# A change to a kernel

A Trainium2 kernel in raw Bass. Each change is traced through the code before it is run; then its result is given, and at the end why.

## The inputs

From the reference program:

~~~python
D_MODEL = 1024
BATCH = 1
SEQ = 256
DEPTH = 1
HEAD_DIM = 64
A_Q_HEADS = D_MODEL // HEAD_DIM
A_KV_HEADS = A_Q_HEADS // 4
A_HALF_WINDOW = 128
B_GROUPS = ((128, 1), (512, 4), (2048, 16))
B_HEADS_PER_GROUP = 4
B_N_HEADS = B_HEADS_PER_GROUP * len(B_GROUPS)
TOTAL_BIAS_HEADS = A_Q_HEADS + B_N_HEADS
N_BUCKETS = 32
MAX_DISTANCE = 1024
N_EXPERTS = 32
TOP_K = 4
D_FF = D_MODEL
SWIGLU_LIMIT = 7.0
SWIGLU_ALPHA = 1.702
EPS = 1e-5
NEG_INF = -1e30
A_Q_W = A_Q_HEADS * HEAD_DIM
A_KV_W = A_KV_HEADS * HEAD_DIM
B_QKV_W = B_N_HEADS * HEAD_DIM
B_OUT_W = B_HEADS_PER_GROUP * HEAD_DIM
IN_WIDTHS = (A_Q_W, A_KV_W, A_KV_W, B_QKV_W, B_QKV_W, B_QKV_W, D_MODEL, D_MODEL)
IN_WIDTH = sum(IN_WIDTHS)
kernel_name = "hybrid_gated_window_dilated_attn_moe"
_drawn_inputs = setup_inputs
def setup_inputs(seed: int = 0) -> dict:
    key = jax.random.key(seed)
    ks = jax.random.split(key, 20)
    nrm = jax.random.normal
    f32 = jnp.float32
    Ly = DEPTH
    return {
        "x": nrm(ks[0], (BATCH, SEQ, D_MODEL), f32),
        "norm_mix": 1.0 + 0.02 * nrm(ks[1], (Ly, D_MODEL), f32),
        "w_in": nrm(ks[2], (Ly, D_MODEL, IN_WIDTH), f32) * D_MODEL ** -0.5,
        "b_in": 0.02 * nrm(ks[3], (Ly, IN_WIDTH), f32),
        "sinks": 0.5 * nrm(ks[4], (Ly, A_Q_HEADS), f32),
        "rel_bias": 0.2 * nrm(ks[5], (N_BUCKETS, TOTAL_BIAS_HEADS), f32),
        "w_branch_a": nrm(ks[6], (Ly, A_Q_W, D_MODEL), f32) * A_Q_W ** -0.5,
        "w_branch_b": nrm(ks[7], (Ly, B_OUT_W, D_MODEL), f32) * B_OUT_W ** -0.5,
        "w_out": nrm(ks[8], (Ly, D_MODEL, D_MODEL), f32) * D_MODEL ** -0.5,
        "norm_ffn": 1.0 + 0.02 * nrm(ks[9], (Ly, D_MODEL), f32),
        "router_w": nrm(ks[10], (Ly, D_MODEL, N_EXPERTS), f32) * D_MODEL ** -0.5,
        "router_b": 0.01 * nrm(ks[11], (Ly, N_EXPERTS), f32),
        "w_gate": nrm(ks[12], (Ly, N_EXPERTS, D_MODEL, D_FF), f32) * D_MODEL ** -0.5,
        "b_gate": 0.01 * nrm(ks[13], (Ly, N_EXPERTS, D_FF), f32),
        "w_up": nrm(ks[14], (Ly, N_EXPERTS, D_MODEL, D_FF), f32) * D_MODEL ** -0.5,
        "b_up": 0.01 * nrm(ks[15], (Ly, N_EXPERTS, D_FF), f32),
        "w_down": nrm(ks[16], (Ly, N_EXPERTS, D_FF, D_MODEL), f32) * D_FF ** -0.5,
        "b_down": 0.01 * nrm(ks[17], (Ly, N_EXPERTS, D_MODEL), f32),
        "norm_final": 1.0 + 0.02 * nrm(ks[18], (D_MODEL,), f32),
    }
def setup_inputs(seed=0):
    import zlib
    import numpy as np
    out = dict(_drawn_inputs(seed))
    spreads = {}
    factors = {'sinks': 64.0,
     'b_gate': 25.131,
     'b_up': 36.86,
     'b_down': 24.117,
     'norm_final': 24.43,
     'norm_mix': 2.826,
     'router_b': 4.802}
    for name, (base, spread) in spreads.items():
        noise = np.random.default_rng([zlib.crc32(name.encode()), seed]).standard_normal(out[name].shape)
        drawn = base * np.exp(spread * noise) if base else spread * noise
        out[name] = __import__('jax').numpy.asarray(drawn.astype(out[name].dtype))
    for name, factor in factors.items():
        out[name] = (out[name] * factor).astype(out[name].dtype)
    return out
~~~

## The kernel

This version passes the check below. Parts that the changes do not touch are left out, as marked.

~~~python
from contextlib import ExitStack
import numpy as np
import concourse.bass as bass
from concourse import mybir
F32 = mybir.dt.float32
F32R = mybir.dt.float32r
I32 = mybir.dt.int32
ALU = mybir.AluOpType
ACT = mybir.ActivationFunctionType
AX = mybir.AxisListType
P = 128
BANK = 512
S, D = 256, 1024
TT = S // P
KC = D // P
DH = 64
QA, KVA = 16, 4
HB, NG = 4, 3
DILATION = (1, 4, 16)
B_HALF = 64
# ... lines 21 to 26 stand in the diff
FAR = 1000.0
LIMIT, ALPHA, EPS, NEG = 7.0, 1.702, 1e-5, -1e30
SCALE = DH ** -0.5
T_QA, T_KA, T_VA, T_QB, T_KB, T_VB, T_GA, T_GB, T_END = np.cumsum(
    [0, QA * DH, KVA * DH, KVA * DH, HB * NG * DH, HB * NG * DH, HB * NG * DH, D, D]) // P
IN_WIDTH = int(T_END) * P
SLOT = 2 * D
PIECE = SLOT // KC
_QA, _KA, _VA, _QB, _KB, _VB, _GA, _GB, _WB = (int(t) * P // PIECE for t in (
    T_QA, T_KA, T_VA, T_QB, T_KB, T_VB, T_GA, T_GB, T_END))
ORDER = [*range(_QB, _GA), *range(_KA, _QB), *range(_QA, _KA), *range(_GA, _WB)]
Q_B, K_B, V_B, K_A, V_A, Q_A, GATE_A, GATE_B, W_B = *(ORDER.index(p) for p in (_QB, _KB, _VB, _KA, _VA, _QA, _GA, _GB)), _WB
W_A = W_B + 1
W_OUT = W_A + D // PIECE
N_PIECES = W_OUT + D // PIECE
RAW, SPLIT = 3, 3
# ... lines 43 to 53 left out
MATRICES = [(e, j) for e in range(E - 2) for j in range(3)] + [
# ... lines 55 to 60 left out
def t5_buckets(rel):
    half = BUCKETS // 2
# ... lines 63 to 66 left out
def constants():
# ... lines 68 to 73 left out
    onehot = (t5_buckets(rel)[None, :] == np.arange(BUCKETS)[:, None]).astype(np.float32)
    mask = np.zeros((NU, 2 * S), np.float32)
    mask[:QA, np.abs(rel) > A_HALF] = NEG
    for g, d in enumerate(DILATION):
        mask[QA + g * HB:QA + (g + 1) * HB, (rel % d != 0) | (np.abs(rel) > B_HALF * d)] = NEG
    return {"square": square, "onehot": onehot, "mask": mask}
def build(nc, io, out, scratch):
    def chunk(k):
        return slice(k * P, (k + 1) * P)
# ... lines 83 to 88 left out
    def of_chunks(o, half):
        return o.rearrange("p (i c) -> p i c", c=KC)[:, :, half * HALF:(half + 1) * HALF]
    B_PAIRS = 2 * NG
    N_PAIRS = B_PAIRS + QA // 2
    FIRST_SLOT = K_A
# ... lines 94 to 99 stand in the diff
        return NG * (j + 1) if j < 2 else B_PAIRS + j - 1
    def mixed_chunk(j):
        return KC + j if j < 2 else j - 2
    N_GATE = W_B - GATE_A
    ctx = ExitStack()
    def sem(name):
        return ctx.enter_context(nc.semaphore(name))
    def area(at):
        here = [at]
# ... lines 109 to 113 left out
    with ctx:
        psum = ctx.enter_context(nc.psum_tensor("psum", [P, 8 * BANK], F32))
        def bank(i, n=1):
            return psum[:, i * BANK:(i + n) * BANK]
# ... lines 118 to 131 left out
        qbT = place("qbT", [P, HB * NG // 2, S])
        kbT = place("kbT", [P, HB * NG // 2, S])
        vb = place("vb", [P, TT, HB * NG * DH])
        qaT = place("qaT", [P, QA // 2, S])
        kaT = place("kaT", [P, KVA, S])
        va = place("va", [P, TT, KVA * DH])
# ... lines 138 to 140 left out
        windows = place("windows", [P, 2, 2, 3 * P])
        PROBS = 4
        probs = place("probs", [P, PROBS, 2, 2, S])
        probsT = place("probsT", [P, 2, 2, TT, S])
        zeros = probsT[:, 0, 0, 0, 0:P]
# ... lines 146 to 151 left out
        columns = place("columns", [P, int(T_END) + KC])
# ... lines 153 to 166 left out
        total = place("total", [P, NG, 4])
# ... lines 168 to 176 left out
        router_bias = place("router_bias", [P, E])
        gain_ffn = place("gain_ffn", [P, KC])
        hidden_ahead = place("hidden_ahead", [P, KC, CAP])
        eps = place("eps", [P, 1])
        once = place("once", [P, 1])
# ... lines 182 to 190 stand in the diff
        mixA_lo = place("mixA_lo", [P, KC, S], F32R)
        here[0] += D * 4
        at_gu_rows = here[0]
        gu_rows = place("gu_rows", [2 * E, D])
        here[0] += D * 4
# ... lines 196 to 229 left out
        squares = [nc.alloc_sbuf_tensor_at(f"squares{i}", [P, D], F32, offset=at) for i, at in enumerate((at_down_bias, at_xT))]
# ... lines 231 to 241 left out
        ident_in, square_in, rows_in, table_in, gu_rows_in, sinks_in = (sem(n) for n in (
            "ident_in", "square_in", "rows_in", "table_in", "gu_rows_in", "sinks_in"))
# ... lines 244 to 253 left out
        h_done, columns_up, columns_done, table_up, table_done = (sem(n) for n in (
            "h_done", "columns_up", "columns_done", "table_up", "table_done"))
# ... lines 256 to 258 left out
        window_in = [sem(f"window_in{i}") for i in range(2)]
# ... lines 260 to 263 left out
        turned_up, turned_copied, weighed = (sem(n) for n in ("turned_up", "turned_copied", "weighed"))
        gates_done, mix_hi_done, mix_lo_done, branch_b_up, branch_b_done = (sem(n) for n in (
            "gates_done", "mix_hi_done", "mix_lo_done", "branch_b_up", "branch_b_done"))
# ... lines 267 to 292 left out
        def is_value(p):
            return V_B <= p < K_A or p == V_A
# ... lines 295 to 300 left out
        def by_parts(m):
            e, kind = MATRICES[m]
            return e in BY_PARTS and kind < 2
# ... lines 304 to 307 left out
        def released(m, part):
            kind = MATRICES[m][1]
            of_expert = 2 * part + 2 if kind < 2 else part + 1
            if m < TAIL:
                return m // 3 * LOADS + (0 if kind < 2 else 2 * PARTS) + of_expert
            return TAIL // 3 * LOADS + (0, 0, 2 * PARTS, 2 * PARTS, 4 * PARTS, 5 * PARTS)[m - TAIL] + of_expert
        PROJ, SCORE, TURN, PV = (0, 1), (2, 3), (4, 5), (6, 7)
        BRANCH_B, BRANCH_A = (2, 3, 1, 0), (2, 3)
        GU_BIAS, COLUMNS, TABLE = 4, 6, 7
        FIRST_BANKS = ((0, 6), (1, 7))
        def proj_out(p, k):
            if p < len(FIRST_BANKS):
                return bank(FIRST_BANKS[p][k])[:, 0:S]
            return bank(PROJ[p % 2])[:, k * S:(k + 1) * S]
        TABLE_PIECE = 2
# ... lines 323 to 333 stand in the diff
                if p >= RAW:
                    sp.wait_ge(*split(p - RAW))
                dst = raw[:, raw_place(p), :]
                if p < W_B:
                    src = io["w_in"][0].rearrange("(c p) n -> p c n", p=P)[:, :, ORDER[p] * PIECE:(ORDER[p] + 1) * PIECE]
                elif p == W_B:
                    src = io["w_branch_b"][0].rearrange("(c p) n -> p c n", p=P)
                elif p < W_OUT:
                    n0 = (p - W_A) * PIECE
                    src = io["w_branch_a"][0].rearrange("(c p) n -> p c n", p=P)[:, :, n0:n0 + PIECE]
                else:
                    src = io["w_out"][0].rearrange("(q c p) n -> q p c n", c=2, p=P)[p - W_OUT]
                sp.dma_start(dst.rearrange("p (c n) -> p c n", c=src.shape[1]), src).then_inc(raw_in[p % RAW], 16)
            for tt in range(TT):
                sp.dma_start(x_sb[:, tt, :], io["x"][0, tt * P:(tt + 1) * P, :]).then_inc(x_in[tt], 16)
            for half in range(2):
                r = slice(half * KC // 2, (half + 1) * KC // 2)
                sp.dma_start(raw[:, raw_place(0), :].rearrange("p (c n) -> p c n", c=KC)[:, r, :],
                             io["w_in"][0].rearrange("(c p) n -> p c n", p=P)[:, r, ORDER[0] * PIECE:(ORDER[0] + 1) * PIECE]
                             ).then_inc(first_in[half], 16)
            load_piece(1)
            sp.dma_start(square[:, 1:, :], io["square"].rearrange("p (k n) -> p k n", k=4)[:, 1:, :]).then_inc(square_in, 16)
# ... lines 356 to 362 stand in the diff
                [P, KVA * DH])).then_inc(sinks_in, 16)
            sp.dma_start(value_bias[:, KVA * DH:], io["b_in"][:, int(T_VB) * P:int(T_GA) * P].to_broadcast(
                [P, HB * NG * DH])).then_inc(sinks_in, 16)
            weights_of = [io[name][0].rearrange("e (p c) n -> e p c n", c=KC) for name in ("w_gate", "w_up", "w_down")]
            def load(m, c0, c1, signal):
                e, kind = MATRICES[m]
                sp.dma_start(ring[m % RING][:, c0:c1, :].rearrange("p c n -> p (c n)"),
                             weights_of[kind][e][:, c0:c1, :].rearrange("p c n -> p (c n)")).then_inc(signal, 16)
            def load_half(m, part):
                load(m, part * HALF, (part + 1) * HALF, place_in[m % RING])
            def load_rest(before, first):
                def free(m, part):
                    sp.wait_ge(used, before + released(m - RING, part))
                steps = 0
                for c0, c1 in zip(OPENING, OPENING[1:]):
                    if c1 % HALF and first:
                        steps += 1
                        sp.wait_ge(first_used, steps)
# ... lines 381 to 403 left out
                for m in range(3 * RING, TAIL):
# ... lines 405 to 407 left out
                    elif MATRICES[m][1] == 0:
# ... lines 409 to 440 left out
            sp.wait_ge(piece_up, W_B)
            load_half(0, 1)
            load_piece(N_PIECES - 4)
            sp.wait_ge(weighed, N_PAIRS)
# ... lines 445 to 447 left out
            sp.wait_ge(piece_up, W_OUT)
            load_half(3, 1)
            sp.wait_ge(sum_done, W_OUT - W_A)
            load_half(1, 0)
            sp.wait_ge(*split(N_PIECES - 2))
            load_half(4, 0)
            sp.wait_ge(piece_up, W_OUT + 2)
            load_split_place(N_PIECES - 3)
            sp.wait_ge(piece_up, W_OUT + 3)
            load_split_place(N_PIECES - 2)
            sp.wait_ge(x2_up, 2 * TT)
            load_split_place(N_PIECES - 1)
            sp.wait_ge(*split(N_PIECES - 1))
            sp.wait_ge(h2_left, TT)
            sp.wait_ge(h2_right, TT)
            load_half(4, 1)
            sp.wait_ge(sumsq_done, TT + 1)
            sp.dma_start(down_bias[:, :], io["b_down"][0]).then_inc(down_bias_in, 16)
            load_rest(0, True)
            sp.wait_ge(passes_done, 1)
            n = sp.value_load(further[0:1, 0:1], min_val=0, max_val=PASSES - 1)
            with sp.If(n > 0):
                with sp.Fori(1, n + 1) as p:
                    for m in range(RING):
                        last = max(range(m, len(MATRICES), RING))
                        sp.wait_ge(used, p * PASS_LOADS + (released(last, PARTS - 1) - PASS_LOADS))
# ... lines 474 to 476 left out
            sp.wait_ge(used, n * PASS_LOADS + (PASS_LOADS - LOADS))
            sp.dma_start(gain_final, io["norm_final"].unsqueeze(0).to_broadcast([P, D])).then_inc(gain_in, 16)
            for tt in range(TT):
                for half in range(2):
                    cols = slice(half * BANK, (half + 1) * BANK)
                    sp.wait_ge(result_done, 2 * tt + half + 1)
                    sp.dma_start(out[0, tt * P:(tt + 1) * P, cols], result[:, tt, cols]).then_inc(y_out, 16)
            sp.wait_ge(y_out, 2 * 16 * TT)
        @block.gpsimd
        def _(pool):
            for half in range(2):
                r = slice(half * SLOT // 2, (half + 1) * SLOT // 2)
                pool.wait_ge(first_hi, half + 1)
                nc.gpsimd.tensor_tensor(piece_lo[:, 0, r], raw[:, raw_place(0), r], piece_hi[:, 0, r].bitcast(F32),
                                        ALU.subtract).then_inc(first_lo, 1)
            pool.wait_ge(table_out, 16)
# ... lines 493 to 500 stand in the diff
            def root_of_sum(at, later=0):
                squared[0] += 1
                act.wait_ge(sumsq_done, squared[0] + later * TT)
                nc.scalar.activation(stats[:, at:at + 1], stats[:, at:at + 1], ACT.Sqrt, bias=eps[:, :],
                                     scale=1.0 / D).then_inc(root_done, 1)
            def split_hi(p):
# ... lines 507 to 511 left out
                nc.scalar.copy(piece_hi[:, p % SPLIT, :], raw[:, raw_place(p), :]).then_inc(hi_done, 1)
            def load_table(i, function):
                nc.scalar.activation(unused[:, i:i + 1], one[:, :], function)
            act.dma_start(ident, io["square"][:, 0:P]).then_inc(ident_in, 16)
            bias_rows = io["b_in"][0].rearrange("(t n) -> t n", n=P)
            for r in (slice(0, 32), slice(32, int(T_END))):
                act.dma_start(rows[r, :], bias_rows[r, :]).then_inc(rows_in, 16)
            act.dma_start(rows[int(T_END):, :], io["norm_mix"][0].rearrange("(t n) -> t n", n=P)).then_inc(rows_in, 16)
# ... lines 520 to 527 left out
            for c in range(KC):
# ... lines 529 to 531 left out
                nc.scalar.activation(hT_hi[:, c, :], bank(2 + c // 2)[:, (c % 2) * S:(c % 2 + 1) * S], ACT.Copy,
                                     scale=columns[:, g:g + 1]).then_inc(hT_hi_done, 1)
            for p in range(1, SPLIT):
                split_hi(p)
            def copy_piece(p):
                act.wait_ge(piece_up, p + 1)
                for k in range(2):
                    src = proj_out(p, k)
                    t = 2 * ORDER[p] + k
                    if p == K_A:
                        g = 2 * (t - int(T_KA))
                        for half in range(2):
                            r = slice(half * DH, (half + 1) * DH)
# ... lines 545 to 554 stand in the diff
            def exps(w):
                act.wait_ge(logits_done, w + 1)
# ... lines 557 to 563 stand in the diff
                    v = more[:, w - NG + 1:w + 1, :]
                    last = nc.scalar.activation(v, v, ACT.Exp)
                elif w >= B_PAIRS:
                    v = more[:, w, :]
                    last = nc.scalar.activation(v, v, ACT.Exp)
                last.then_inc(exps_done, 1)
            def copy_turned(w):
                if w >= 2:
# ... lines 572 to 582 stand in the diff
                v = gates[:, i].rearrange("p f s -> p (f s)")
                nc.scalar.activation(v, v, ACT.Sigmoid).then_inc(gates_done, 1)
            for p in range(W_B + 1):
                slot_no = p - FIRST_SLOT
                if p == TABLE_PIECE + 2:
                    act.wait_ge(table_done, 1)
                    act.dma_start(scratch, table).then_inc(table_out, 16)
# ... lines 590 to 599 left out
                if slot_no + 2 == N_PAIRS - 1:
                    act.wait_ge(scores_up, N_PAIRS)
                    for j, name in enumerate(("b_gate", "b_up")):
                        act.dma_start(gu_rows[j * E:(j + 1) * E, :], io[name][0]).then_inc(gu_rows_in, 16)
                    act.dma_start(router_bias[:, :], io["router_b"].to_broadcast([P, E])).then_inc(moe_in, 16)
                    act.dma_start(gain_ffn[:, :], io["norm_ffn"][0].rearrange("(p c) -> p c", c=KC)).then_inc(moe_in, 16)
# ... lines 606 to 613 left out
            act.dma_start(router[:, :, :], io["router_w"][0].rearrange("(p c) e -> p c e", c=KC)).then_inc(moe_in, 16)
            act.wait_ge(gu_bias_up, 1)
            nc.scalar.copy(gu_bias[:, :, :, :].rearrange("p e c j -> p (c j) e"),
                           bank(GU_BIAS).rearrange("p (k e) -> p k e", e=E)).then_inc(gu_bias_done, 1)
            split_hi(W_B + SPLIT)
            for m in range(W_OUT - W_A):
                act.wait_ge(sum_done, m + 1)
                nc.scalar.copy(mergedT_hi[:, 2 * m:2 * m + 2, :].rearrange("p c s -> p (c s)"),
# ... lines 622 to 625 left out
            for tt in range(TT):
# ... lines 627 to 631 left out
                nc.scalar.copy(h2T[tt][:, 0:KC // 2, :], bank(2 * tt).rearrange("p (c s) -> p c s", s=P)).then_inc(h2T_left, 1)
                root_of_sum(8 + tt)
            for tt in range(TT):
                act.wait_ge(shift_done, tt + 1)
                nc.scalar.activation(weights[:, tt, :], logits[:, tt, :], ACT.Exp,
                                     bias=few[:, tt:tt + 1]).then_inc(exp_done, 1)
            def copy_gathered(pair, to=xT):
                for k in range(KC):
# ... lines 640 to 643 left out
                    at = k % (KC // 2) * 2 * CAP
                    last = nc.scalar.activation(to[:, k, :], bank(DOWN if k < KC // 2 else GATHER)[:, at:at + 2 * CAP],
# ... lines 646 to 652 left out
            with act.Fori(0, n_passes) as p:
# ... lines 654 to 658 left out
                def copy_left(it):
                    act.wait_ge(gu_half, it + 1)
                    nc.scalar.copy(gu[:, 0:BANK].rearrange("p (c i) -> p i c", c=HALF), every(bank(GU))).then_inc(gu_left, 1)
                def sigmoids(it):
                    for half in range(2):
                        f = slice(half * KC // 2, (half + 1) * KC // 2)
                        act.wait_ge(gate_done, 2 * it + half + 1)
                        nc.scalar.activation(sig[:, f, :], gate_c[:, f, :], ACT.Sigmoid, scale=ALPHA).then_inc(sig_done, 1)
                def expert(pair, odd, gathered=None, to=xT):
# ... lines 668 to 674 left out
                    nc.scalar.copy(y_half[:, :], bank(DOWN)).then_inc(y_copied, 1)
# ... lines 676 to 691 left out
                nc.scalar.copy(y_half[:, :], bank(DOWN)).then_inc(y_copied, 1)
# ... lines 693 to 702 left out
        def _(pe):
            mm, tr = nc.tensor.matmul, nc.tensor.transpose
            def mm3(o, a_hi, a_lo, b_hi, b_lo, first, last, **more):
                mm(o, a_hi, b_hi, start=first, stop=False, **more)
                mm(o, a_hi, b_lo, start=False, stop=False, **more)
                return mm(o, a_lo, b_hi, start=False, stop=last, **more)
            pe.wait_ge(zeros_done, 1)
            for _ in range(WARM):
                mm(bank(TABLE)[:, 0:P], zeros, zeros, start=True, stop=True)
# ... lines 712 to 723 left out
            def project(p):
# ... lines 725 to 733 left out
                hi = piece_hi[:, p % SPLIT, :].rearrange("p (c n) -> p c n", c=KC)
                lo = piece_lo[:, p % SPLIT, :].rearrange("p (c n) -> p c n", c=KC)
                values = is_value(p)
                if p < len(FIRST_BANKS):
                    def term(w, x, first, last, w_done=None, x_done=None):
                        for c in range(KC):
# ... lines 740 to 743 left out
                            for k in range(2):
                                done = mm(proj_out(p, k), w[:, c, k * P:(k + 1) * P], x[:, c, :],
                                          start=first and c == 0, stop=last and c == KC - 1)
                        return done
                    if p == 0:
                        term(hi, hT_hi, True, False, first_hi, hT_hi_done)
                        term(hi, hT_lo, False, False, None, hT_lo_done)
                        term(lo, hT_hi, False, True, first_lo).then_inc(piece_up, 1)
                    else:
                        pe.wait_ge(hi_done, 1)
                        term(hi, hT_hi, True, False)
                        term(hi, hT_lo, False, False)
                        pe.wait_ge(*split(1))
                        term(lo, hT_hi, False, True).then_inc(piece_up, 1)
                    return
                for k in range(2):
                    o = bank(PROJ[p % 2])[:, k * S:(k + 1) * S]
# ... lines 761 to 766 stand in the diff
                last.then_inc(piece_up, 1)
            def scores(w):
                t = tile_of(w)
                if w == 0:
                    pe.wait_ge(qkv_copied, V_B)
                if w == B_PAIRS:
                    pe.wait_ge(keys_done, 1)
                if w >= B_PAIRS:
                    done = Q_A + (w - B_PAIRS) // 2 + 1
                    pe.wait_ge(qkv_copied, done - n_values(done))
                if w >= 1:
                    pe.wait_ge(logits_done, w)
                for iq in range(2):
# ... lines 780 to 786 stand in the diff
                pe.wait_ge(norm_done, w + 1)
# ... lines 788 to 794 stand in the diff
                    last.then_inc(turned_up, 1)
            def weigh(w):
                pe.wait_ge(turned_copied, 2 * w + 2)
                pe.wait_ge(values_copied, n_values(K_A) if w < B_PAIRS else n_values(GATE_A))
                j = w // NG if w < B_PAIRS else w - B_PAIRS + 2
                if j >= 2:
                    pe.wait_ge(mix_lo_done, j - 1)
                first, final = (w % NG == 0, w % NG == NG - 1) if w < B_PAIRS else (True, True)
                for jt in range(TT):
                    for i in range(2):
                        if w < B_PAIRS:
                            col = (w % NG * HB + w // NG * 2 + i) * DH
                            values = vb[:, jt, col:col + DH]
# ... lines 808 to 814 stand in the diff
            for p in range(1, W_B):
                project(p)
                if p == TABLE_PIECE:
                    pe.wait_ge(table_in, 48)
                    pe.wait_ge(qkv_copied, len(FIRST_BANKS))
                    mm(bank(TABLE)[0:NU, :], rel_sb, onehot, start=True, stop=True).then_inc(table_up, 1)
# ... lines 821 to 831 left out
            hi, lo = parts(W_B, 2)
            pe.wait_ge(mix_lo_done, 2)
            def branch_b(k):
                if k >= 2:
                    pe.wait_ge(gate_copied, N_GATE)
                for f in (2 * k, 2 * k + 1):
                    for c in range(2):
                        o = bank(BRANCH_B[k])[:, f % 2 * S:(f % 2 + 1) * S]
                        r = slice(f * P, (f + 1) * P)
                        last = mm3(o, hi[:, c, r], lo[:, c, r], mixB_hi[:, c, :], mixB_lo[:, c, :], c == 0, c == 1)
# ... lines 842 to 849 left out
            for m in range(W_OUT - W_A):
                hi, lo = parts(W_A + m, KC)
# ... lines 852 to 855 left out
                for k in range(2):
                    r = slice(k * P, (k + 1) * P)
                    for c in range(KC):
                        if m == 0 and k == 0:
                            pe.wait_ge(mix_lo_done, 2 + c + 1)
                        last = mm3(bank(BRANCH_A[m % 2])[:, k * S:(k + 1) * S], hi[:, c, r], lo[:, c, r],
                                   mixA_hi[:, c, :], mixA_lo[:, c, :], c == 0, c == KC - 1)
                last.then_inc(piece_up, 1)
                if m == 0:
                    pe.wait_ge(gu_rows_in, 32)
                    pe.wait_ge(turned_copied, 2 * N_PAIRS)
# ... lines 867 to 869 left out
            def turn_tokens(tt):
                pe.wait_ge(h2_left, tt + 1)
                pe.wait_ge(h2_right, tt + 1)
                for c in range(KC):
                    last = tr(bank(2 * tt + c // 4)[:, (c % 4) * P:(c % 4 + 1) * P], h2[:, tt, chunk(c)], ident)
                    if c % 4 == 3:
                        last.then_inc(h2T_up, 1)
            def route(tt, within=None):
                for c in range(KC):
# ... lines 879 to 882 left out
                    last = mm(bank(LOGITS[tt])[:, 0:E], h2T[tt][:, c, :], router[:, c, :], start=c == 0, stop=c == KC - 1)
                last.then_inc(logits_up, 1)
            pe.wait_ge(gu_bias_done, 1)
            for m in range(N_PIECES - W_OUT):
                hi, lo = parts(W_OUT + m, 2)
                pe.wait_ge(merged_lo_done, m + 1)
                for tt in range(TT):
                    for k in range(2):
# ... lines 891 to 893 left out
                        r = slice(tt * P, (tt + 1) * P)
                        for nb in range(2):
                            cols = slice(nb * BANK, (nb + 1) * BANK)
                            last = mm3(bank(Y + 2 * tt + nb), mergedT_hi[:, c, r], mergedT_lo[:, c, r],
                                       hi[:, k, cols], lo[:, k, cols], c == 0, False, skip_group_check=True)
# ... lines 899 to 906 left out
            def gather_first(tt, half):
                for c in range(half * KC // 2, (half + 1) * KC // 2):
                    at = c % (KC // 2) * 2 * CAP
# ... lines 910 to 912 left out
            def rank_first():
                pe.wait_ge(chosen_done, 1)
                mm(bank(RANKS[0])[:, 0:E], tri, chosen[:, 0, :], start=True, stop=True).then_inc(rank_up, 1)
# ... lines 916 to 928 left out
            mm(bank(RANKS[1])[:, 0:E], tri, at_edge[:, 1, :], start=False, stop=True).then_inc(rank_up, 1)
            pe.wait_ge(chosen_done, 2)
            mm(bank(COUNT)[:, 0:E], ones, chosen[:, 0, :], start=True, stop=False)
            mm(bank(COUNT)[:, 0:E], ones, chosen[:, 1, :], start=False, stop=True).then_inc(count_up, 1)
# ... lines 933 to 1021 left out
            def step(p, e, m0, first=False, bias=False):
                it = p * E + e
                odd = m0 // 3 % 2
                pair = p * PAIRS + (e - odd) // 2
                gathers = pair + 1 if odd else None
                if e >= 2 * LATE - 2:
                    gathers = pair + 1 + odd if e < 2 * LATE else None
                gate_up(p, it, odd, pair, m0, it, gathers, first,
                        xT_late if e // 2 == LATE else xT)
                turn_gate_up(it, 0)
                if first:
                    return_tokens(1, 0)
                else:
                    y_taken(it)
                    add_to_tokens(0)
                turn_gate_up(it, 1)
                if first:
                    return_tokens(1, 1)
                else:
                    add_to_tokens(1)
                if bias:
                    add_down_bias(p)
                if first:
                    pe.wait_ge(weightT_done, p + 1)
                def before_chunk(k):
                    if k == 0 and gathers is not None:
                        pe.wait_ge(xT_half, gathers + 1)
                    if k == KC - 2:
                        if gathers is not None:
                            pe.wait_ge(xT_done, gathers + 1)
                        turn_spread(it)
                down = arrived(p, m0 + 2)
                for h in range(PARTS):
                    pe.wait_ge(hidden_done, 2 * it + 2 * h // PARTS + 1)
                    down_part(bank(DOWN), h, down, hidden, before_chunk)
# ... lines 1057 to 1093 left out
            with pe.Fori(0, n_passes) as p:
                for e in range(HEAD):
                    step(p, e, 3 * e, first=e == 0)
                for e in range(HEAD, E - 2):
                    step(p, e, 3 * e, bias=e == BIAS_EXPERT)
# ... lines 1099 to 1104 left out
        def _(dve):
            v = nc.vector
            done = [0]
            def step(ins):
                done[0] += 1
                ins.then_inc(vec, 1)
                dve.wait_ge(vec, done[0])
            def inverse_rms(at, n):
                dve.wait_ge(root_done, n)
                step(v.reciprocal(stats[:, at:at + 1], stats[:, at:at + 1]))
            def split_lo(p):
# ... lines 1116 to 1118 left out
                v.tensor_tensor(piece_lo[:, p % SPLIT, :], raw[:, raw_place(p), :],
                                piece_hi[:, p % SPLIT, :].bitcast(F32), ALU.subtract).then_inc(lo_done, 1)
# ... lines 1121 to 1128 left out
            for t0, t1, scale in ((T_QA, T_KA, SCALE), (T_KA, T_QB, 1.0), (T_QB, T_KB, SCALE), (T_KB, T_END + KC, 1.0)):
                r = slice(int(t0), int(t1))
                last = v.tensor_scalar(columns[:, r], bank(COLUMNS)[:, r], scale, None, ALU.mult)
            last.then_inc(columns_done, 1)
            for half in range(2):
                r = slice(half * SLOT // 2, (half + 1) * SLOT // 2)
                dve.wait_ge(first_in[half], 16)
                v.tensor_copy(piece_hi[:, 0, r], raw[:, raw_place(0), r]).then_inc(first_hi, 1)
            for c in range(KC):
                dve.wait_ge(hT_hi_done, 2 * (c // 2) + 2)
                g = int(T_END) + c
                v.scalar_tensor_tensor(hT_lo[:, c, :], bank(2 + c // 2)[:, (c % 2) * S:(c % 2 + 1) * S],
                                       columns[:, g:g + 1], hT_hi[:, c, :].bitcast(F32), ALU.mult,
                                       ALU.subtract).then_inc(hT_lo_done, 1)
            def copy_gates(p):
                dve.wait_ge(piece_up, p + 1)
                for k in range(2):
                    t = 2 * ORDER[p] + k
                    f = t - int(T_GA)
                    last = v.tensor_scalar(gates[:, f // KC, f % KC, :], bank(PROJ[p % 2])[:, k * S:(k + 1) * S],
                                           columns[:, t:t + 1], None, ALU.add)
                last.then_inc(gate_copied, 1)
            def logits_of(w):
                if w >= PROBS:
                    dve.wait_ge(turned_up, 2 * (w - PROBS) + 2)
                dve.wait_ge(window_in[w % 2], 16 * (w // 2 + 1))
                dve.wait_ge(scores_up, w + 1)
                head = heads_of(w)
                for i in range(2):
# ... lines 1158 to 1165 stand in the diff
                    sk = sinks[:, head:head + 2].unsqueeze(2).to_broadcast([P, 2, 2])
                    v.tensor_tensor(more[:, w, :].rearrange("p (i q) -> p i q", i=2), sk,
                                    minus_peak[:, w, :].rearrange("p (i q) -> p i q", i=2), ALU.add).then_inc(logits_done, 1)
                elif w % NG == NG - 1:
                    step(last)
                    own = slice(w - NG + 1, w + 1)
                    step(v.tensor_reduce(both[:, 0, :], minus_peak[:, own, :].rearrange("p g c -> p c g"), AX.X, ALU.min))
                    v.tensor_tensor(more[:, own, :], both[:, 0:1, :].to_broadcast([P, NG, 4]), minus_peak[:, own, :],
                                    ALU.subtract).then_inc(logits_done, 1)
                else:
                    last.then_inc(logits_done, 1)
            def normalise(w):
                if w < B_PAIRS:
                    if w % NG == 0:
                        own = slice(w, w + NG)
                        dve.wait_ge(exps_done, w + NG)
                        step(v.tensor_tensor(total[:, :, :], den[:, own, :], more[:, own, :], ALU.mult))
                        step(v.tensor_reduce(both[:, 1, :], total[:, :, :].rearrange("p g c -> p c g"), AX.X, ALU.add))
                        step(v.reciprocal(both[:, 1, :], both[:, 1, :]))
                        step(v.tensor_tensor(ratio[:, own, :], more[:, own, :], both[:, 1:2, :].to_broadcast([P, NG, 4]),
                                             ALU.mult))
                else:
                    dve.wait_ge(exps_done, w + 1)
                    step(v.tensor_tensor(den[:, w, :], den[:, w, :], more[:, w, :], ALU.add))
                    step(v.reciprocal(ratio[:, w, :], den[:, w, :]))
# ... lines 1191 to 1203 stand in the diff
                split_lo(p)
            def copy_values(p):
                dve.wait_ge(sinks_in, 48)
                dve.wait_ge(piece_up, p + 1)
                r0 = 0 if p == V_A else (1 + p - V_B) * PIECE
                dst = va[:, :, :] if p == V_A else vb[:, :, (p - V_B) * PIECE:(p - V_B + 1) * PIECE]
                v.tensor_tensor(dst, bank(PROJ[p % 2]).rearrange("p (k s) -> p k s", k=2),
                                value_bias[:, r0:r0 + PIECE].unsqueeze(1).to_broadcast([P, TT, PIECE]),
                                ALU.add).then_inc(values_copied, 1)
            for p in range(1, W_B + 1):
# ... lines 1214 to 1220 stand in the diff
                if is_value(p - 1):
                    copy_values(p - 1)
                if p - 1 >= GATE_A:
                    copy_gates(p - 1)
                if 0 <= slot_no + 2 < N_PAIRS:
# ... lines 1226 to 1231 left out
                if p - 1 == K_A:
                    dve.wait_ge(qkv_copied, K_A + 1 - n_values(K_A + 1))
                    v.tensor_copy(kaT[DH:P, 0::2, :], kaT[0:DH, 0::2, :])
                    v.tensor_copy(kaT[0:DH, 1::2, :], kaT[DH:P, 1::2, :]).then_inc(keys_done, 1)
# ... lines 1236 to 1248 left out
            for m in range(W_OUT - W_A):
# ... lines 1250 to 1256 left out
                v.tensor_tensor(products[:, m % 2, :], products[:, m % 2, :], g[:, 1, :], ALU.add).then_inc(sum_done, 1)
                dve.wait_ge(sum_done, m + 1)
                dve.wait_ge(merged_hi_done, m + 1)
                v.tensor_tensor(mergedT_lo[:, 2 * m:2 * m + 2, :].rearrange("p c s -> p (c s)"), products[:, m % 2, :],
                                mergedT_hi[:, 2 * m:2 * m + 2, :].bitcast(F32).rearrange("p c s -> p (c s)"),
                                ALU.subtract).then_inc(merged_lo_done, 1)
# ... lines 1263 to 1271 left out
            def copy_right(tt):
                for half, done_sem in enumerate((h2_left, h2_right)):
                    dve.wait_ge(x2_up, 2 * tt + half + 1)
                    cols = slice(half * BANK, (half + 1) * BANK)
                    v.tensor_tensor(by_chunk(h2[:, tt, :], half), in_order(bank(Y + 2 * tt + half)),
                                    in_order(x_sb[:, tt, cols]), ALU.add).then_inc(done_sem, 1)
# ... lines 1278 to 1281 left out
            def first_choice(tt):
                inverse_rms(8 + tt, TT + tt + 1)
                dve.wait_ge(logits_up, tt + 1)
                step(v.scalar_tensor_tensor(logits[:, tt, :], bank(LOGITS[tt])[:, 0:E], stats[:, 8 + tt:9 + tt],
                                            router_bias[:, :], ALU.mult, ALU.add))
                step(v.max(top8[:, tt, :], logits[:, tt, :]))
# ... lines 1288 to 1290 left out
            def count_edge(tt):
                dve.wait_ge(above_done, tt + 1)
                step(v.tensor_reduce(few[:, 2 + tt:3 + tt], above[:, tt, :], AX.X, ALU.add))
                v.tensor_scalar(few[:, tt:tt + 1], top8[:, tt, 0:1], -1.0, None, ALU.mult).then_inc(shift_done, 1)
                step(v.tensor_tensor_scan(running[:, tt, :], ones[:, 0:E], at_edge[:, tt, :], few[:, 2 + tt:3 + tt],
                                          ALU.mult, ALU.add))
            def final_choice(tt):
# ... lines 1298 to 1300 left out
                v.tensor_tensor(chosen[:, tt, :], above[:, tt, :], at_edge[:, tt, :], ALU.add).then_inc(chosen_done, 1)
                dve.wait_ge(chosen_done, tt + 1)
                step(v.tensor_scalar(running[:, tt, :], chosen[:, tt, :], -FAR, FAR, ALU.mult, ALU.add))
            def rank_of(tt):
                dve.wait_ge(rank_up, tt + 1)
                step(v.tensor_tensor(rank[:, tt, 0:E], running[:, tt, :], bank(RANKS[tt])[:, 0:E], ALU.add))
# ... lines 1307 to 1336 left out
            step(v.tensor_reduce(few[0:1, 8:9], bank(COUNT)[0:1, 0:E], AX.X, ALU.max))
            step(v.tensor_scalar(few[0:1, 9:8 + PASSES], limits[0:1, :], few[0:1, 8:9], None, ALU.is_lt))
            step(v.tensor_reduce(few[0:1, 12:13], few[0:1, 9:8 + PASSES], AX.X, ALU.add))
            v.tensor_copy(further[:, :], few[0:1, 12:13]).then_inc(passes_done, 1)
            for p in range(1, PASSES):
                step(v.tensor_scalar(rank[:, :, p * E:(p + 1) * E], rank[:, :, 0:E], float(-CAP * p), None, ALU.add))
            dve.wait_ge(exp_done, TT)
            step(v.tensor_tensor(weights[:, :, :], weights[:, :, :], chosen[:, :, :], ALU.mult))
            step(v.tensor_reduce(few[:, 4:4 + TT], weights[:, :, :], AX.X, ALU.add))
            step(v.reciprocal(few[:, 4:4 + TT], few[:, 4:4 + TT]))
# ... lines 1347 to 1351 left out
            with dve.Fori(0, n_passes) as p:
                def swiglu(it, e, gate_up_used, product):
                    dve.wait_ge(used, gate_up_used)
                    v.tensor_copy(gu[:, BANK:D].rearrange("p (c i) -> p i c", c=HALF), every(bank(GU + 1))).then_inc(gu_right, 1)
                    for half in range(2):
                        f = slice(half * KC // 2, (half + 1) * KC // 2)
                        n = 2 * it + half + 1
                        dve.wait_ge(guT_up, n)
                        v.tensor_tensor(guT[:, f, :, :].rearrange("p c j s -> p (c j) s"),
                                        bank(GU + half).rearrange("p (k s) -> p k s", s=CAP),
                                        gu_bias[:, bass.ds(e, 1), f, :].rearrange("p o c j -> p (o c j)").unsqueeze(2)
                                        .to_broadcast([P, KC, CAP]), ALU.add).then_inc(guT_done, 1)
# ... lines 1364 to 1369 left out
                        v.scalar_tensor_tensor(hidden[:, f, :], hidden[:, f, :], 1.0, gate_c[:, f, :], ALU.add,
# ... lines 1371 to 1407 left out
            for tt in range(TT):
                inverse_rms(16 + tt, n_passes * TT + (TT + tt + 1))
                for half in range(2):
                    cols = slice(half * BANK, (half + 1) * BANK)
# ... lines 1412 to 1415 left out
def kernel(**inputs):
    import concourse.bacc as bacc
    from concourse.bass_utils import run_bass_kernel_spmd
    nc = bacc.Bacc("TRN2", target_bir_lowering=False, num_devices=1)
    given = {name: np.ascontiguousarray(inputs[name]) for name in INPUTS}
    given.update(constants())
    arrays, io = {}, {}
    for name, a in given.items():
# ... lines 1424 to 1430 stand in the diff
~~~

## The check

Each version is built for the chip and then run in the instruction-level simulator with its race detector on. The run must end, and the outputs must be finite and agree with the reference within bounds. A version can fail by a data race, a semaphore race, a deadlock, NaN or inf, wrong values, a read of memory that it has not written, or a refusal by the build. The simulator fills memory that was never written with NaN and refuses most reads of bytes that still belong to an earlier tile.

## Change 1, to the kernel above

~~~diff
--- before.py
+++ after.py
@@ -21,6 +21,8 @@
 A_HALF = 128
 NU = QA + HB * NG
 BUCKETS, MAX_DISTANCE = 32, 1024
+NEAR = 2 * S
+ROW = NEAR + S
 E, TOPK = 32, 4
 CAP = 64
 PASSES = S // CAP
@@ -94,6 +96,14 @@
     MIXED = 2 + QA // 2
     def heads_of(w):
         return QA + w % NG * HB + w // NG * 2 if w < B_PAIRS else 2 * (w - B_PAIRS)
+    def dilated(w):
+        return w < B_PAIRS and w % NG > 0
+    def by_token(o):
+        return o.rearrange("p (u c) -> p u c", c=2)
+    def by_parity(o):
+        return o.rearrange("p (c u) -> p u c", c=2)
+    def keys_of(w):
+        return P if dilated(w) else S
     def tile_of(w):
         return w % NG * 2 + w // NG if w < B_PAIRS else w - B_PAIRS
     def mixed_by(j):
@@ -182,9 +192,9 @@
         assert here[0] <= nc.sbuf_usable_end, (here[0], nc.sbuf_usable_end)
         h = gates[:, 0].rearrange("p c s -> p (c s)").rearrange("p (t d) -> p t d", t=TT)
         probs_flat = probs[:, :, :, :, :].rearrange("p a b c d -> p (a b c d)")
-        onehot = probs_flat[0:BUCKETS, 0:2 * S]
-        table = probs_flat[0:NU, 2 * S:4 * S]
-        rel_sb = probs_flat[0:BUCKETS, 4 * S:4 * S + NU]
+        onehot = probs_flat[0:BUCKETS, 0:NEAR]
+        table = probs_flat[0:NU, NEAR:NEAR + ROW]
+        rel_sb = probs_flat[0:BUCKETS, NEAR + ROW:NEAR + ROW + NU]
         value_bias = gates[:, 1].rearrange("p c s -> p (c s)")[:, 0:(KVA + HB * NG) * DH]
         place, here = area(at_qk)
         mixA_hi = place("mixA_hi", [P, KC, S], F32R)
@@ -323,11 +333,16 @@
         GU, GATHER, DOWN, Y = 0, 2, 3, 4
         LOGITS, RANKS, COUNT = (0, 1), (0, 1), 0
         def window(w, i, iq):
-            return windows[:, w % 2, i, iq * P:iq * P + S]
+            at = 0 if dilated(w) else 1 - iq if w < B_PAIRS else iq * P
+            return windows[:, w % 2, i, at:at + keys_of(w)]
         def mixed(j):
             return (mixB_hi[:, j, :], mixB_lo[:, j, :]) if j < 2 else (mixA_hi[:, j - 2, :], mixA_lo[:, j - 2, :])
         def mix_bank(j):
             return bank(PV[j % 2])[:, 0:S]
+        def weighed_of(j):
+            return mix_bank(j) if j >= 2 else by_parity(mix_bank(j))
+        def in_tokens(o, j):
+            return o[:, ::-1] if j >= 2 else by_token(o)[:, ::-1, :]
         @block.sync
         def _(sp):
             def load_piece(p):
@@ -356,7 +371,7 @@
             load_piece(2)
             sp.dma_start(rel_sb, io["rel_bias"]).then_inc(table_in, 16)
             sp.dma_start(onehot, io["onehot"]).then_inc(table_in, 16)
-            sp.dma_start(table, io["mask"]).then_inc(table_in, 16)
+            sp.dma_start(table[:, 0:NEAR], io["mask"]).then_inc(table_in, 16)
             load_piece(3)
             sp.dma_start(sinks[:, :], io["sinks"].to_broadcast([P, QA])).then_inc(sinks_in, 16)
             sp.dma_start(value_bias[:, 0:KVA * DH], io["b_in"][:, int(T_VA) * P:int(T_QB) * P].to_broadcast(
@@ -493,8 +508,15 @@
             for w in range(N_PAIRS):
                 if w >= 2:
                     pool.wait_ge(logits_done, w - 1)
-                src = bass.AP(scratch.tensor, heads_of(w) * 2 * S, [[1, P], [2 * S, 2], [1, 3 * P]])
-                pool.dma_start(windows[:, w % 2, :, :], src).then_inc(window_in[w % 2], 16)
+                at = heads_of(w) * ROW
+                if dilated(w):
+                    first, apart, n = at + NEAR, 1, P
+                elif w < B_PAIRS:
+                    first, apart, n = at, 2, S + 1
+                else:
+                    first, apart, n = at, 1, 3 * P
+                src = bass.AP(scratch.tensor, first, [[apart, P], [ROW, 2], [1, n]])
+                pool.dma_start(windows[:, w % 2, :, 0:n], src).then_inc(window_in[w % 2], 16)
         @block.scalar
         def _(act):
             squared = [0]
@@ -545,10 +567,15 @@
                             last = nc.scalar.activation(kaT[r, g + half, :], src[r, :], ACT.Identity,
                                                         bias=columns[r, t:t + 1])
                     elif K_B <= p < V_B:
-                        last = nc.scalar.activation(kbT[:, t - int(T_KB), :], src, ACT.Identity,
-                                                    bias=columns[:, t:t + 1])
+                        dst = kbT[:, t - int(T_KB), :]
+                        if p > K_B:
+                            dst, src = by_parity(dst), by_token(src)
+                        last = nc.scalar.activation(dst, src, ACT.Identity, bias=columns[:, t:t + 1])
                     else:
-                        dst = qbT[:, t - int(T_QB), ::-1] if p < K_B else qaT[:, t, ::-1]
+                        if p < K_B:
+                            dst, src = by_parity(qbT[:, t - int(T_QB), :])[:, ::-1, :], by_token(src)
+                        else:
+                            dst = qaT[:, t, ::-1]
                         last = nc.scalar.activation(dst, src, ACT.Identity, bias=columns[:, t:t + 1],
                                                     scale=SCALE)
                 last.then_inc(qkv_copied, 1)
@@ -557,7 +584,7 @@
                 for i in range(2):
                     for iq in range(2):
                         c = 2 * i + iq
-                        v = probs[:, w % PROBS, i, iq, :]
+                        v = probs[:, w % PROBS, i, iq, 0:keys_of(w)]
                         last = nc.scalar.activation(v, v, ACT.Exp, bias=minus_peak[:, w, c:c + 1], scale=-1.0,
                                                     accum_out=den[:, w, c:c + 1])
                 if w < B_PAIRS and w % NG == NG - 1:
@@ -572,11 +599,12 @@
                     act.wait_ge(weighed, w - 1)
                 for i in range(2):
                     act.wait_ge(turned_up, 2 * w + i + 1)
-                    nc.scalar.copy(probsT[:, w % 2, i].rearrange("p a b -> p (a b)"),
-                                   bank(TURN[i])).then_inc(turned_copied, 1)
+                    n = TT * keys_of(w)
+                    nc.scalar.copy(probsT[:, w % 2, i].rearrange("p a b -> p (a b)")[:, 0:n],
+                                   bank(TURN[i])[:, 0:n]).then_inc(turned_copied, 1)
             def mix_hi(j):
                 act.wait_ge(weighed, mixed_by(j))
-                nc.scalar.copy(mixed(j)[0][:, ::-1], mix_bank(j)).then_inc(mix_hi_done, 1)
+                nc.scalar.copy(in_tokens(mixed(j)[0], j), weighed_of(j)).then_inc(mix_hi_done, 1)
             def mixes_after(w):
                 return [j for j in range(MIXED) if mixed_by(j) == w + 1]
             def gate(i):
@@ -761,6 +789,7 @@
                     r = slice(k * P, (k + 1) * P)
                     for c in range(KC):
                         if values:
+                            r = slice(k, S, 2) if V_B < p < V_B + NG else slice(k * P, (k + 1) * P)
                             last = mm3(o, hT_hi[:, c, r], hT_lo[:, c, r], hi[:, c, :], lo[:, c, :], c == 0, c == KC - 1)
                         else:
                             last = mm3(o, hi[:, c, r], lo[:, c, r], hT_hi[:, c, :], hT_lo[:, c, :], c == 0, c == KC - 1)
@@ -780,7 +809,9 @@
                     for i in range(2):
                         r = slice(i * DH, (i + 1) * DH)
                         q, k = (qbT[r, t, :], kbT[r, t, :]) if w < B_PAIRS else (qaT[r, t, :], kaT[r, t // 2, :])
-                        last = mm(bank(SCORE[i])[:, iq * S:(iq + 1) * S], q[:, iq * P:(iq + 1) * P], k,
+                        if dilated(w):
+                            k = k[:, iq * P:(iq + 1) * P]
+                        last = mm(bank(SCORE[i])[:, iq * S:iq * S + keys_of(w)], q[:, iq * P:(iq + 1) * P], k,
                                   start=True, stop=True)
                 last.then_inc(scores_up, 1)
             def turn(w):
@@ -788,7 +819,7 @@
                 for i in range(2):
                     if w >= 1:
                         pe.wait_ge(turned_copied, 2 * w - 1 + i)
-                    for jt in range(TT):
+                    for jt in range(keys_of(w) // P):
                         for iq in range(2):
                             at = jt * S + iq * P
                             last = tr(bank(TURN[i])[:, at:at + P], probs[:, w % PROBS, i, iq, jt * P:(jt + 1) * P], ident)
@@ -808,7 +839,11 @@
                         else:
                             kv = (w - B_PAIRS) // 2
                             values = va[:, jt, kv * DH:(kv + 1) * DH]
-                        last = mm(mix_bank(j)[i * DH:(i + 1) * DH, :], values, probsT[:, w % 2, i, jt, :],
+                        queries, turned = slice(0, S), probsT[:, w % 2, i, jt, :]
+                        if dilated(w):
+                            queries = chunk(jt)
+                            turned = probsT[:, w % 2, i, 0, queries]
+                        last = mm(mix_bank(j)[i * DH:(i + 1) * DH, queries], values, turned,
                                   start=first and jt == 0, stop=final and jt == TT - 1)
                 last.then_inc(weighed, 1)
             project(0)
@@ -1158,8 +1193,9 @@
                     for iq in range(2):
                         c = 2 * i + iq
                         floor = 3.0e38 if w < B_PAIRS else minus_sinks[:, head + i:head + i + 1]
+                        n = keys_of(w)
                         last = v.tensor_tensor_reduce(
-                            probs[:, w % PROBS, i, iq, :], bank(SCORE[i])[:, iq * S:(iq + 1) * S], window(w, i, iq), -1.0,
+                            probs[:, w % PROBS, i, iq, 0:n], bank(SCORE[i])[:, iq * S:iq * S + n], window(w, i, iq), -1.0,
                             floor, ALU.add, ALU.min, minus_peak[:, w, c:c + 1])
                 if w >= B_PAIRS:
                     step(last)
@@ -1191,13 +1227,14 @@
                 for i in range(2):
                     for iq in range(2):
                         c = 2 * i + iq
-                        p = probs[:, w % PROBS, i, iq, :]
+                        p = probs[:, w % PROBS, i, iq, 0:keys_of(w)]
                         last = v.tensor_scalar(p, p, ratio[:, w, c:c + 1], None, ALU.mult)
                 last.then_inc(norm_done, 1)
             def mix_lo(j):
                 dve.wait_ge(mix_hi_done, j + 1)
                 hi, lo = mixed(j)
-                v.tensor_tensor(lo[:, ::-1], mix_bank(j), hi[:, ::-1].bitcast(F32), ALU.subtract).then_inc(mix_lo_done, 1)
+                v.tensor_tensor(in_tokens(lo, j), weighed_of(j), in_tokens(hi, j).bitcast(F32),
+                                ALU.subtract).then_inc(mix_lo_done, 1)
             def mixes_after(w):
                 return [j for j in range(MIXED) if mixed_by(j) == w + 1]
             for p in range(1, SPLIT):
@@ -1214,7 +1251,8 @@
                 slot_no = p - FIRST_SLOT
                 if p == TABLE_PIECE + 1:
                     dve.wait_ge(table_up, 1)
-                    v.tensor_tensor(table, table, bank(TABLE)[0:NU, :], ALU.add).then_inc(table_done, 1)
+                    v.tensor_tensor(table[:, NEAR:], table[:, 1:NEAR:2], bank(TABLE)[0:NU, 1::2], ALU.add)
+                    v.tensor_tensor(table[:, 0:NEAR], table[:, 0:NEAR], bank(TABLE)[0:NU, :], ALU.add).then_inc(table_done, 1)
                 if p == TABLE_PIECE + 2:
                     dve.wait_ge(sinks_in, 48)
                     v.tensor_scalar(minus_sinks[:, :], sinks[:, :], -1.0, None, ALU.mult)
@@ -1424,7 +1462,7 @@
         arrays[f"in_{name}"] = a
         io[name] = nc.dram_tensor(f"in_{name}", a.shape, mybir.dt.from_np(a.dtype), kind="ExternalInput").ap()
     out = nc.dram_tensor("out", (1, S, D), F32, kind="ExternalOutput").ap()
-    scratch = nc.dram_tensor("bias_table", (NU, 2 * S), F32, kind="Internal").ap()
+    scratch = nc.dram_tensor("bias_table", (NU, ROW), F32, kind="Internal").ap()
     build(nc, io, out, scratch)
     r = run_bass_kernel_spmd(nc, [arrays], core_ids=[0])
     return r.results[0]["out"]
~~~

### Trace

1. Hunks in order.
- `NEAR = 512`, `ROW = 768`.
- Helpers `dilated` (w = 1, 2, 4, 5), `by_token`, `by_parity`, `keys_of` (128 or 256).
- `table` grows to 768 columns of `probs_flat`; `rel_sb` moves to column 1280.
- `window` offsets; `weighed_of`, `in_tokens`.
- Mask DMA fills `table[:, 0:512]` only.
- Pool window DMA: new start, partition step, length.
- `copy_piece`: parity layout for `qbT` and for `kbT` at `p > K_B`.
- `exps`, `copy_turned`: narrowed to `keys_of(w)`; `mix_hi` via the new views.
- `project`: stride-2 stationary operand for value pieces V_B+1, V_B+2.
- `scores`, `turn`: 128 keys for dilated pairs, banks SCORE and TURN.
- `weigh`: each matmul of a dilated pair writes half of the mix bank.
- `logits_of`, `normalise`, `mix_lo`: narrowed or permuted.
- DVE: one added `tensor_tensor` before the in-place add on `table`.
- `scratch` becomes (28, 768).

2. Added DVE instruction and its neighbour. After `dve.wait_ge(table_up, 1)`:
first: `v.tensor_tensor(table[:, NEAR:], table[:, 1:NEAR:2], bank(TABLE)[0:NU, 1::2], ALU.add)`, with no `then_inc`;
second: `v.tensor_tensor(table[:, 0:NEAR], table[:, 0:NEAR], bank(TABLE)[0:NU, :], ALU.add).then_inc(table_done, 1)`.
The first reads odd columns 1..511 of `table` and writes 512..767. The second reads and writes 0..511. There is no read-after-write between them, but the second overwrites bytes that the first reads: a write-after-read on one engine. Is it ordered? No `step`, no `wait_ge` stands between them. The Trainium skill's page "VectorE: DVE Perf Modes" says the pipeline flush after an op is a start-to-start gap and not a visibility fence, and that an instruction which is not held can start earlier. Its measured failure concerns read-after-write. The page "PSUM — Partial Sum Buffer" states that the VectorE queue is strict FIFO, so the second instruction starts its stream after the first has issued its own. Both stream upward; the writer of column c follows its own read of column c, which comes after the first instruction's reads in the same in-order read stream. On that reading the data is right. Whether two unsynchronised accesses of this kind count as ordered for the race detector, the Trainium skill does not say. The question stays open and is weighed last.

3. Is the first instruction's write covered for `act.dma_start(scratch, table)`? ACT waits `table_done` ≥ 1, raised by the second instruction only. The passing code uses the same form (`last.then_inc(columns_done, 1)` after four writes), and the FIFO statement above puts the first write ahead of the second's completion. All 768 columns are written before the store: 0..511 by the mask DMA, 512..767 by the new instruction. The mask is visible through `pe.wait_ge(table_in, 48)` then `table_up`. Operands: one SBUF input, one PSUM input, shapes [28, 256] each; legal.

4. Aliases in `probs_flat` (4096 columns): `onehot` 0..511, `table` 512..1279, `rel_sb` 1280..1307; disjoint. Slot 0 of `probs` is 0..1023, slot 1 is 1024..2047, so `table` now reaches into slot 1. `logits_of(1)` writes slot 1 after `window_in[1]` ≥ 16, whose DMA follows `pool.wait_ge(table_out, 16)`. The store of `table` is complete by then.

5. Window arithmetic. The old window at partition p, key k, half iq reads column p + 128·iq + k, with reversed query s = 255 − (128·iq + p); so column = k − s + 255, and odd columns are even distances. New `qbT`: `by_parity(...)[:, ::-1, :]` puts token 2u + c at position c·128 + 127 − u, so half iq = c, partition p = 127 − u, s = 254 − 2p + iq.
w = 0, 3: column = k + 2p + 1 − iq. DMA has `apart = 2`, `n = 257`, and `at = 1 - iq`: reads 2p + (1 − iq) + k. Agrees. Largest column 254 + 256 = 510; 257 ≤ 384 fits `windows`.
Dilated: key k = 2v + iq, column = 2v + 2p + 1, the odd entry number v + p, stored at NEAR + v + p. DMA start `at + NEAR`, `apart = 1`, `n = 128`: agrees; largest index 254 < 256. Dilations 4 and 16 mask all odd distances, so dropping opposite-parity keys loses nothing.
w = 13: heads 14, 15, column up to 127 + 383 = 510, row step `ROW`. w = 5: heads 26, 27, last address 27·768 + 766 < 28·768. In bounds.

6. Layouts of keys and values. Each piece is 256 columns, one group. `p == K_B` (tiles 0, 1, group 0) stays in token order, matching step 5; `p > K_B` gives position c·128 + v, and `k[:, iq * P:(iq + 1) * P]` picks parity iq. `tile_of(w) = w % 3 * 2 + w // 3` gives tiles 2..5 for dilated w. Values: `slice(k, S, 2)` for p = V_B+1, V_B+2 puts parity k into `vb[:, k, ...]`. A stepped stationary operand on float32r is new; the step is 2 elements along the partition, and the Trainium skill does not say it is forbidden.

7. `turn`, `copy_turned`. Dilated: jt = 0 only, transposes at columns 0 and 128 of TURN[i]; the copy takes n = 256 columns, both written. The inner-loop end is at printed `last.then_inc(turned_up, 1)`, once per i as before; counts 2w + i + 1 hold. `probs` columns 128..255 of a dilated pair are read by nobody: `exps`, `normalise`, `turn` all stop at 128.

8. Accumulation in `weigh`, j = 0, bank 6. w = 0, jt = 0: `start=True` for i = 0 (partitions 0..63) and i = 1 (64..127), different quadrants, all 256 columns written, bits set. jt = 1 adds. w = 1, 2: jt = 0 adds on columns 0..127 from `probsT[..., 0, 0:128]` with even values; jt = 1 on 128..255 with odd values. No second `start` clears anything. `stop` is set only on the matmuls into columns 128..255 at w = 2; `last_mm` has no effect on the chip, and the half 0..127 is read after `weighed` ≥ 3.

9. `mix_hi`, `mix_lo`. Source `by_parity(bank)[u', c]` = position c·128 + u' = token 2(127 − u') + c. Destination `by_token(o)[:, ::-1, :][u', c]` = token 2(127 − u') + c. They match. The merge across groups uses `minus_peak[:, own, :]` per (partition, 2i + iq), and all three groups share the new query layout.

10. Weighing. Indices, counts and values hold throughout. One pair of accesses has no semaphore between them: the read of `table[:, 1:NEAR:2]` and the following in-place write of `table[:, 0:NEAR]`. Step 2 leaned on FIFO issue, but issue order is not completion order, and the cited page gives no guarantee that the first instruction has finished reading when the second begins to write. The kernel's own in-place reuse on DVE goes through `step`; this pair has none. It occurs on every schedule and early, at p = TABLE_PIECE + 1. Lesser risks are a refusal of the stepped float32r operand or of the partial `stop`. The forecast is a data race on `table`, with a pass as the close alternative if same-engine write-after-read counts as ordered.

Verdict before the run: it fails with a data race (chance of passing: 45 in 100).

### Result

The version failed with a data race.

~~~text
RaceCondition: Single-core race (core 0)
WRITE(probs_62) without proper synchronization with prior op READ(probs_62) which is DVE instruction #27, but this WRITE is only synchronized with DVE instructions through #24.
Prior Instruction I-6753 : DVE TensorTensor wait:S[table_up]>=1 out=[dt.float32@probs_62_set+1024:[[4096, 28], [1, 256]]] in=[dt.float32@probs_62_set+513:[[4096, 28], [2, 256]], dt.float32@psum_set+3585:[[4096, 28], [2, 256]]] op=AluOpType.add 
Current Instruction I-6754 : DVE TensorTensor out=[dt.float32@probs_62_set+512:[[4096, 28], [1, 512]]] in=[dt.float32@probs_62_set+512:[[4096, 28], [1, 512]], dt.float32@psum_set+3584:[[4096, 28], [1, 512]]] op=AluOpType.add  update:S[table_done]++1
~~~

## Trying a fix

Steps 2 and 10 found this fault: prior I-6753, DVE instruction #27, reads `table[:, 1:NEAR:2]` in `probs_62`, and current I-6754 overwrites it, synchronized only through #24. The repair must let DVE observe #27's completion first, which the kernel's own `step` does.

~~~diff
--- before.py
+++ after.py
@@ -1252,5 +1252,5 @@
                 if p == TABLE_PIECE + 1:
                     dve.wait_ge(table_up, 1)
-                    v.tensor_tensor(table[:, NEAR:], table[:, 1:NEAR:2], bank(TABLE)[0:NU, 1::2], ALU.add)
+                    step(v.tensor_tensor(table[:, NEAR:], table[:, 1:NEAR:2], bank(TABLE)[0:NU, 1::2], ALU.add))
                     v.tensor_tensor(table[:, 0:NEAR], table[:, 0:NEAR], bank(TABLE)[0:NU, :], ALU.add).then_inc(table_done, 1)
                 if p == TABLE_PIECE + 2:
~~~

`step` raises `vec` on the first addition and waits for that count, so its reads and its write of columns 512 to 767 finish before the in-place addition starts. `done[0]` moves with it, and `table_done` keeps its count. The race should go. What could still show is a fault it hid, chiefly the final `stop` in `weigh` over half the mix bank or the stepped operand in `project`; the index arithmetic agrees, so a pass is likelier. Chance of passing: 84 in 100.

The patched version passed the check.

The run confirms the cause: the race is gone, and the stepped operand in `project` and the partial `stop` in `weigh` passed too. The patch cures the fault by ordering the in-place write after the read, and keeps the whole change. No printed line shows another place to mend. The patched version was not run on a chip.

## Why change 1 failed

The rule that decides the case comes from the message: a DVE write over bytes that an earlier DVE instruction reads needs synchronization (a wait or an explicit drain), even on the same engine. Before the change the in-place add needed none, because the printed code shows no earlier DVE reader of `table`, and the mask DMA that filled it was covered through `table_in` and `table_up`.

Harm on a chip is not settled (not run). The Trainium skill's "VectorE: DVE Perf Modes" measures stale data for a same-engine read-after-write; this pair is a write-after-read. An early write would add the bias twice to the columns from `NEAR` on.

The trace in hindsight. The forecast was right. Step 2 found the pair and step 10 decided on it; the result settles step 2's open question: the detector does not accept queue order for this write-after-read. One remark is too broad: step 10 says that in-place reuse on DVE goes through `step`, but the printed in-place add on `products` is followed by a wait on `sum_done` instead; the conclusion does not depend on it. Step 2's "the data is right" and step 3's completion order were inferred from FIFO queue order; neither is tested on a chip. The patched version keeps step 10's lesser risks, the stepped float32r operand and the partial `stop`, so build and simulator accept both. Step 7's "once per i" rested on the indentation of `last.then_inc(turned_up, 1)`; step 4's order of `logits_of(1)` rests on the printed waits on `window_in` and `table_out`.

To carry over. When a raw Bass change leaves a DVE instruction that overwrites bytes which an earlier DVE instruction reads, check that a wait (directly or through another engine) or an explicit drain before the write covers the completion of the read. The race detector does not take queue order on DVE as ordering a write after a read.
